# A change to a kernel

A Trainium2 kernel in raw Bass. Each change is traced through the code before it is run; then its result is given, and at the end why.

## The inputs

From the reference program:

~~~python
D_MODEL = 1024
BATCH = 1
SEQ = 256
DEPTH = 1
SSD_EXPAND = 2
D_INNER = SSD_EXPAND * D_MODEL
SSD_HEAD_DIM = 64
SSD_HEADS = D_INNER // SSD_HEAD_DIM
SSD_GROUPS = 8
SSD_STATE = 128
SSD_CONV = 5
SSD_CHUNK = 128
CONV_DIM = D_INNER + 2 * SSD_GROUPS * SSD_STATE
ATTN_HEAD_DIM = 64
ATTN_Q_HEADS = D_MODEL // ATTN_HEAD_DIM
ATTN_KV_HEADS = 4
ATTN_WIDTH = ATTN_Q_HEADS * ATTN_HEAD_DIM
KV_WIDTH = ATTN_KV_HEADS * ATTN_HEAD_DIM
WINDOW = 128
BLOCK = 128
N_BUCKETS = 32
MAX_DISTANCE = 128
D_FF = 4 * D_MODEL
EPS = 1e-6
IN_SPLITS = (D_INNER, CONV_DIM, 2 * SSD_HEADS, ATTN_WIDTH, KV_WIDTH, KV_WIDTH, 2 * D_MODEL)
N_IN = sum(IN_SPLITS)
GRID_W = 64
N_HEADS = 8
HEAD_DIM = 64
ATTN_WIDTH_2 = N_HEADS * HEAD_DIM
CONV_WIDTH = D_MODEL // 2
CONV_K = 3
WIN_ROWS_MAX = 8
WIN_COLS = 16
Q_COL_BLOCK = 16
KEY_COL_SPAN = 32
D_FF_2 = 4 * D_MODEL
NEG_INF = -1e30
PROJ_SPLITS = [ATTN_WIDTH_2, ATTN_WIDTH_2, ATTN_WIDTH_2, CONV_WIDTH, CONV_WIDTH, CONV_WIDTH, D_MODEL]
def setup_inputs(seed=0):
    out = dict(first_inputs(seed))
    for name, value in second_inputs(seed + 1).items():
        if name != "x":
            out[name + "_2"] = value
    return out
def setup_inputs(seed=0):
    import zlib
    import numpy as np
    out = dict(_drawn_inputs(seed))
    spreads = {}
    factors = {'attn_sink': 8.0,
     'norm1_g_2': 4.884,
     'q_norm_g_2': 64.0,
     'k_norm_g_2': 64.0,
     'norm2_g_2': 35.408,
     'rpb_2': 8.0}
    for name, (base, spread) in spreads.items():
        noise = np.random.default_rng([zlib.crc32(name.encode()), seed]).standard_normal(out[name].shape)
        drawn = base * np.exp(spread * noise) if base else spread * noise
        out[name] = __import__('jax').numpy.asarray(drawn.astype(out[name].dtype))
    for name, factor in factors.items():
        out[name] = (out[name] * factor).astype(out[name].dtype)
    return out
~~~

## The kernel

This version passes the check below. Parts that the changes do not touch are left out, as marked.

~~~python
import math
from contextlib import ExitStack
import concourse.bass as bass
from concourse import mybir
F32 = mybir.dt.float32
F32R = mybir.dt.float32r
I32 = mybir.dt.int32
ALU = mybir.AluOpType
ACT = mybir.ActivationFunctionType
AX_X = mybir.AxisListType.X
P = 128
TOK = 256
RT = TOK // P
D = 1024
EPS = 1e-6
NEG = -1e30
D_INNER = 2048
HEADS = 32
GROUPS = 8
PER_GROUP = HEADS // GROUPS
GW = D_INNER // GROUPS
# ... lines 22 to 64 left out
PARAMS = [
    ("ident", P), ("gain", 32), ("flip", P), ("tri", 4 * P), ("ssd_gain", 16), ("conv_w", 5 * 32), ("conv_b", 32),
# ... lines 67 to 72 left out
PARAM_COLS = sum(w for _, w in PARAMS)
# ... lines 74 to 96 left out
def build(nc, w_stream, w_dt, x_in, params_in, table_in, onehot_in, gate_bias_in, post_in, rpb_in,
# ... lines 98 to 100 left out
    with ctx:
        base = (nc.sbuf_base + 31) // 32 * 32
        def at(name, shape, offset, dt=F32):
            return nc.alloc_sbuf_tensor_at(name, shape, dt, offset=base + offset)
# ... lines 105 to 117 left out
        tri = param("tri").rearrange("p (m k) -> p m k", m=4)
# ... lines 119 to 135 left out
        neg_sink = scratch("neg_sink", [P, Q_HEADS])
        dt = scratch("dt", [P, RT, 2 * HEADS])
        adt = scratch("adt", [P, RT, 2 * HEADS])
        sums = scratch("sums", [P, 4, HEADS])
        ssq = scratch("ssq", [P, 4])
        root = scratch("root", [P, 2])
        rstd = scratch("rstd", [P, 2])
        row_scale = scratch("row_scale", [P, 3, 2])
        soft = scratch("soft", [P, 2, 6, 4])
        gstat = scratch("gstat", [P, 3, RT * GROUPS])
        hstat = scratch("hstat", [P, 3, 2 * RT * HEADS2])
        y_off = scratch("y_off", [P, RT, GW])
        junk = at("junk", [P, GW], 157760)
        assert top[0] <= 83968, top[0]
        ht_hi = at("ht_hi", [P, 8, TOK], 83968, F32R)
        ht_lo = at("ht_lo", [P, 8, TOK], 92160, F32R)
        ot_hi = at("ot_hi", [P, 8, TOK], 100352, F32R)
        ot_lo = at("ot_lo", [P, 8, TOK], 108544, F32R)
        x = at("x", [P, RT, D], 100352)
        g_post = at("g_post", [P, 2, D], 108544)
        bc = at("bc", [P, 16, TOK], 116736)
        btok = at("btok", [P, RT, 1024], 133120)
        conv_in = [at(f"conv_in{i}", [P, 4, XROW], 141376 + 8256 * i) for i in range(2)]
        conv_acc = [at(f"conv_acc{i}", [P, 4, TOK], 141376 + 8256 * i + 4160) for i in range(2)]
        xtok = at("xtok", [P, RT, D_INNER], 159584)
        dtw = at("dtw", [P, 6, RT, 2 * HEADS], 159584)
        dt_feat = at("dt_feat", [P, TOK], 162656)
        x_first = at("x_first", [P, RT, D], 116736)
        bias1 = at("bias1", [P, Q_HEADS, BIAS_W], 175968)
        q_t = at("q_t", [P, 8, TOK], 200544)
        k_t = at("k_t", [P, 2, TOK], 208736)
        v_tok = at("v_tok", [P, RT, 256], 210784)
        logit1 = [at(f"logit1_{i}", [P, 4, TOK], 116736 + 4096 * i) for i in range(2)]
        prob_t1 = [at(f"prob_t1_{i}", [P, RT, 4, P], 124928 + 4096 * i) for i in range(2)]
        onehot = at("onehot", [33, REL_W], 133120)
        table = at("table", [33, Q_HEADS], 135168)
# ... lines 172 to 182 stand in the diff
        ndt_wide = at("ndt_wide", [P, 4, 4, HEADS], 184160)
        cum_hi = at("cum_hi", [P, 4, P], 178016, F32R)
        cum_lo = at("cum_lo", [P, 4, P], 180064)
        cum_sign = at("cum_sign", [P, 4, P], 182112)
        cum = at("cum", [P, 4, P], 198496)
        cum_l = [at("cum_l0", [P, 2, PER_GROUP, P], 194400, F32R), at("cum_l1", [P, 2, PER_GROUP, P], 202592, F32R)]
        cum_s = [at("cum_s0", [P, 4, P], 206688, F32R), at("cum_s1", [P, 4, P], 155712, F32R)]
        state = at("state", [P, 2, GW], 208736)
        x_state = at("x_state", [P, 2, GW], 210784)
        yt_hi = at("yt_hi", [P, 16, TOK], 116736, F32R)
        yt_lo = at("yt_lo", [P, 16, TOK], 133120, F32R)
        ff_hi = at("ff_hi", [P, 32, TOK], 116736, F32R)
        ff_lo = at("ff_lo", [P, 32, TOK], 149504, F32R)
        hn = at("hn", [P, RT, D], 198656)
        ff_tmp = [at(f"ff_tmp{i}", [P, 512], 206848 + 2048 * i) for i in range(2)]
        square_out = [at(f"square_out{i}", [P, 512], 206848 + 2048 * i) for i in range(2)]
        qk2 = at("qk2", [P, RT, 1024], 116736)
        v2 = at("v2", [P, RT, 512], 124928)
        qk2_t = at("qk2_t", [P, 8, TOK], 129024)
        cb2 = at("cb2", [P, 4, TOK], 137216)
        cc2 = at("cc2", [P, 4, TOK], 141312)
        acc2 = at("acc2", [P, 4, TOK], 145408)
        z2 = at("z2", [P, 4, XROW2], 149504)
        co_hi = at("co_hi", [P, 4, TOK], 153664, F32R)
        co_lo = at("co_lo", [P, 4, TOK], 157760, F32R)
        logit2 = [at(f"logit2_{i}", [P, 4, TOK], 161856 + 4096 * i) for i in range(2)]
        prob_t2 = [at(f"prob_t2_{i}", [P, RT, 4, P], 170048 + 4096 * i) for i in range(2)]
        bias2 = at("bias2", [P, RT, HEADS2, TOK], 178240)
        gates2 = at("gates2", [P, RT, 2 * D], 194624)
        o2_hi = at("o2_hi", [P, 4, TOK], 108544, F32R)
        o2_lo = at("o2_lo", [P, 4, TOK], 112640, F32R)
        scale_wide = at("scale_wide", [P, RT, P], 198656)
        scale_row = at("scale_row", [P, 2, TOK], 199680)
        ps = ctx.enter_context(nc.psum_tensor("ps", [P, 8, 512], F32))
        def sem(name):
            return ctx.enter_context(nc.semaphore(name))
# ... lines 219 to 233 left out
        conv_tap0, conv_tapped, conv_silu = sem("conv_tap0"), sem("conv_tapped"), sem("conv_silu")
        inverse_ready, ndt_ready = sem("inverse_ready"), sem("ndt_ready")
        decay_scaled, far_ready, x_state_ready = sem("decay_scaled"), sem("far_ready"), sem("x_state_ready")
# ... lines 237 to 254 left out
        def ready(eng, key):
            eng.wait_ge(*where[key][2])
        def emptied(eng, key):
            eng.wait_ge(drained[where[key][0]], where[key][1] + 1)
        def drain_of(key):
            return drained[where[key][0]], 1
# ... lines 261 to 264 left out
        def _(pe):
# ... lines 266 to 553 left out
            def conv_turn(c):
                pe.wait_ge(conv_silu, c + 1)
# ... lines 556 to 563 left out
            def decay_sums():
                claim("sums", 7)
                pe.wait_ge(adt_ready, 1)
                for i, (m, c, d) in enumerate(((1, 0, 1), (0, 1, 0), (3, 1, 1), (2, 0, 0))):
                    ins = pe.matmul(ps[:, 7, i * HEADS:i * HEADS + HEADS], tri[:, m],
                                    adt[:, c, d * HEADS:d * HEADS + HEADS], start=True, stop=True)
                ins.then_inc(*fill_of("sums"))
            def ssd_diagonal(g):
                claim(("y", g), 4)
                pe.wait_ge(decay_scaled, 2 * (g + 1))
                for c in range(RT):
                    for h in range(PER_GROUP):
                        o = c * GW + h * HD
                        f = g * GW + h * HD
                        ins = pe.matmul(ps[:, 4, o:o + HD], decay[g % 2][c][:, h, :], xtok[:, c, f:f + HD],
# ... lines 579 to 587 left out
            def ssd_decay(g, c):
                pe.wait_ge(cum_s_ready, g + 1)
                if g == 0 and c == 0:
                    pe.wait_ge(far_ready, 1)
                for d in range(2):
                    key = ("decay", g, c, d)
# ... lines 594 to 596 left out
                    pe.matmul(ps[:, 5 + d, :], unit[:, :], far[:, d].unsqueeze(1).to_broadcast([P, PER_GROUP, P]),
                              start=False, stop=True).then_inc(*fill_of(key))
            def cumulate():
                claim("cum", 5)
                pe.wait_ge(adt_wide_ready, 1)
                for u in range(4):
                    pe.matmul(ps[:, 5, u * P:u * P + P], adt_wide[:, u].rearrange("p q h -> p (q h)"),
                              tri[:, u % 2], start=True, stop=False)
# ... lines 605 to 607 left out
            def ssd_cb(g):
                claim(("cb", g), 7)
# ... lines 610 to 612 left out
                ins.then_inc(*fill_of(("cb", g)))
# ... lines 614 to 620 left out
            def ssd_between(s):
                if 0 <= s - 26 < GROUPS:
                    ssd_decay(s - 26, 1)
                if 0 <= s - 27 < GROUPS:
# ... lines 625 to 629 left out
            for s in range(SLOTS):
# ... lines 631 to 685 left out
                if 0 <= s - 25 < GROUPS:
                    if s == 25:
                        pe.wait_ge(conv_silu, 8)
# ... lines 689 to 731 left out
        def _(sp):
# ... lines 733 to 754 left out
        def _(act):
# ... lines 756 to 760 left out
            def split_hi(s):
# ... lines 762 to 766 left out
                act.activation(split_home(s)[0][:, 0:width(s)], raw[s % RAW_RING][:, 0:width(s)],
                               ACT.Copy).then_inc(hi_ready, 1)
# ... lines 769 to 781 left out
            def turned_hi_gain(name, j, dest, column):
                ready(act, (name, j))
                for i in range(2):
                    ins = act.activation(dest[:, 2 * j + i, :],
                                         ps[:, bank((name, j)), i * TOK:i * TOK + TOK],
                                         ACT.Copy, scale=column(2 * j + i))
                ins.then_inc(turned_hi, 1)
            def mix_hi(j):
                for q in range(4):
                    ready(act, (f"mix{j}", q))
                    act.activation(ht_hi[:, 2 * q:2 * q + 2, :],
                                   ps[:, bank((f"mix{j}", q)), :].rearrange("p (a b) -> p a b", a=2),
                                   ACT.Copy).then_inc(turned_hi, 1)
# ... lines 795 to 802 left out
            def norm2_hi(r):
                for k in range(2):
                    ready(act, ("norm2", r, k))
                    for i in range(4):
                        f = 4 * k + i
                        ins = act.activation(ht_hi[:, f, r * P:r * P + P],
                                             ps[:, bank(("norm2", r, k)), i * P:i * P + P],
                                             ACT.Copy, scale=gain[:, 2, f:f + 1])
# ... lines 811 to 820 left out
            def decay_exps(g, c):
                for d, dest in enumerate((decay[g % 2][c], decay_back[c])):
                    key = ("decay", g, c, d)
                    ready(act, key)
                    if d == 0 and g >= 2:
                        ready(act, ("y", g - 2))
                    if d == 1 and g:
                        act.wait_ge(decay_scaled, 2 * g - 1 + c)
                    act.activation(dest[:, :, :], ps[:, 5 + d, :].rearrange("p (h l) -> p h l", h=PER_GROUP),
                                   ACT.Exp).then_inc(*drain_of(key))
            def values_hi(a):
                r, tile = a // 4, 2 * (a % 4)
                ready(act, ("a1o", a))
                act.activation(ot_hi[:, tile:tile + 2, r * P:r * P + P],
                               ps[:, 7, 0:2 * P].rearrange("p (h i) -> p h i", h=2),
                               ACT.Copy).then_inc(ot_hi_ready, 1)
            def prob_out(name, a, half, prob_t):
                key = (name + "p", a, half)
                ready(act, key)
                act.activation(prob_t[a % 2][:, :, 2 * half:2 * half + 2, :],
                               ps[:, 6 + half, :].rearrange("p (j h i) -> p j h i", j=2, h=2),
                               ACT.Copy).then_inc(*drain_of(key))
            def feed_forward(name, c):
                first = 8 * (name == "mi2") + c
                for half in range(2):
                    key = (name, c, half)
                    ready(act, key)
                    if c or name == "mi2":
                        act.wait_ge(ff_ready, 2 * first - 1 + half)
                    act.activation(ff_tmp[half][:, :], ps[:, bank(key), :], ACT.Relu).then_inc(*drain_of(key))
                for half in range(2):
                    act.wait_ge(square_ready, 2 * first + half + 1)
                    act.activation(ff_hi[:, 4 * c + 2 * half:4 * c + 2 * half + 2, :],
                                   ff_tmp[half][:, :].rearrange("p (a b) -> p a b", a=2),
                                   ACT.Copy).then_inc(ff_hi_ready, 1)
            norm(0, x_first)
            take_root(1)
            split_hi(0)
            act.wait_ge(first_params_landed, 16)
            for j in range(4):
# ... lines 861 to 866 stand in the diff
                if s == S_Q2 - 2:
                    split_hi(S_Q2 + 1)
                name, form, chunk, part, opens, closes = slots[s]
                if s == 0:
                    ready(act, "rel")
                    act.activation(rel_row[:, :], ps[0:Q_HEADS, 4, :], ACT.Copy).then_inc(*drain_of("rel"))
                if s == 1:
                    act.wait_ge(params_landed, 16)
                    act.activation(a_pos[:, :], param("a_log"), ACT.Exp).then_inc(a_ready, 1)
                if name == "q" and closes:
                    for half in range(2):
                        ready(act, ("q", chunk, half))
                        f = 4 * chunk + 2 * half
                        act.activation(q_t[:, f:f + 2, ::-1],
                                       ps[:, bank(("q", chunk, half)), :].rearrange("p (a b) -> p a b", a=2),
                                       ACT.Copy).then_inc(*drain_of(("q", chunk, half)))
                if name == "kv" and closes:
                    for half, dest in enumerate((k_t, v_tok)):
                        ready(act, ("kv", 0, half))
                        act.activation(dest[:, :, :],
                                       ps[:, bank(("kv", 0, half)), :].rearrange("p (a b) -> p a b", a=2),
                                       ACT.Copy).then_inc(*drain_of(("kv", 0, half)))
                if s == S_DT + 1:
                    act.wait_ge(dt_neg, 1)
                    act.activation(dtw[:, 2], dtw[:, 1], ACT.Exp).then_inc(dt_exp, 1)
                if s >= 11 and (s - 11) % 2 == 0 and (s - 11) // 2 < 8:
                    c = (s - 11) // 2
                    act.wait_ge(conv_tapped, 4 * (c + 1))
                    if c == 4:
                        ready(act, ("a1o", 7))
                    dest = conv_acc[c % 2][:, :, :] if c < 4 else bc[:, 4 * (c - 4):4 * (c - 4) + 4, :]
                    act.activation(dest, conv_acc[c % 2][:, :, :], ACT.Silu).then_inc(conv_silu, 1)
                if 0 <= s - 10 < 8 and s % 2:
                    values_hi(s - 10)
                if s >= 11 and (s - 11) % 2 == 0 and (s - 11) // 2 < 6:
                    c = (s - 11) // 2
# ... lines 903 to 907 left out
                    act.activation(dest, ps[:, 4, :], ACT.Copy).then_inc(*drain_of(("turn", c, 0)))
                if s == 9:
                    ready(act, "sums")
                    act.activation(sums[:, :, :], ps[:, 7, 0:4 * HEADS].rearrange("p (a b) -> p a b", a=4),
                                   ACT.Exp).then_inc(*drain_of("sums"))
                if 0 <= s - 8 < 8:
                    exps(s - 8, logit1, 0, True)
                if name == "xbc" and closes:
                    c = chunk
                    k = c % 2
                    if c == 0:
                        act.wait_ge(pads_zero, 1)
                    if c >= 2:
                        act.wait_ge(conv_tapped, 4 * (c - 1))
                        if c - 2 < 4:
                            ready(act, ("turn", c - 2, 1))
                    for half in range(2):
                        key = ("xbc", c, half)
                        ready(act, key)
                        act.activation(conv_in[k][:, 2 * half:2 * half + 2, PAD:PAD + TOK],
                                       ps[:, bank(key), :].rearrange("p (a b) -> p a b", a=2),
                                       ACT.Copy).then_inc(*drain_of(key))
                    if 0 <= s - 10 < 8:
                        values_hi(s - 10)
                    for i in range(4):
                        if i % 2 == 0:
                            emptied(act, ("xbc", c, i // 2))
                        f = 4 * c + i
                        act.activation(conv_acc[k][:, i, :], conv_in[k][:, i, PAD:PAD + TOK], ACT.Identity,
                                       scale=conv_w[:, 2, f:f + 1], bias=conv_b[:, f:f + 1]).then_inc(conv_tap0, 1)
                if 0 <= s - 9 < 8:
                    prob_out("a1", s - 9, 0, prob_t1)
                    prob_out("a1", s - 9, 1, prob_t1)
                if s == 18:
                    ready(act, "cum")
                    act.activation(cum_hi[:, :, :], ps[:, 5, :].rearrange("p (u l) -> p u l", u=4),
                                   ACT.Copy).then_inc(cum_hi_ready, 1)
                if 0 <= s - 28 < GROUPS:
                    g = s - 28
                    act.wait_ge(gated, g + 1)
                    for c in range(RT):
                        if g or c:
                            act.wait_ge(gsq_ready, 2 * g + c)
# ... lines 951 to 965 stand in the diff
                    act.activation(state[:, :, :], ps[:, 7, :].rearrange("p (a b) -> p a b", a=2),
                                   ACT.Copy).then_inc(*drain_of(key))
                if name == "z" and closes:
                    for r in range(RT):
                        key = ("z", chunk, r)
                        ready(act, key)
                        act.activation(zg[:, r, chunk * 512:chunk * 512 + 512], ps[:, bank(key), :],
                                       ACT.Silu).then_inc(*drain_of(key))
                if s == 35:
                    act.wait_ge(gmean_ready, 1)
                    act.activation(gstat[:, 2, :], gstat[:, 1, :], ACT.Sqrt).then_inc(groot_ready, 1)
                if s == S_GATE + 7:
                    for c in range(4):
                        for r in range(RT):
                            emptied(act, ("gate", c, r))
                    act.activation(gates[:, :, :], gates[:, :, :], ACT.Sigmoid).then_inc(gate_ready, 1)
                if 36 <= s < 40:
                    for j in range(2 * (s - 36), 2 * (s - 36) + 2):
                        turned_hi_gain("yt", j, yt_hi, lambda f: ssd_gain[:, f:f + 1])
                if s == S_WO - 1:
                    mix_hi(0)
                if s == S_MI - 1:
                    act.preload_act_table(ACT.Sqrt)
                    for r in range(RT):
                        post_squares("wo", r, 2, 2)
                    for j in range(4):
                        turned_hi_gain("norm1", j, ht_hi, lambda f: gain[:, 1, f:f + 1])
                if s == S_MI:
                    norm(1, x)
                    take_root(4)
                if name in ("mi", "mi2") and closes:
                    feed_forward(name, chunk)
                if s == S_Q2 - 1:
                    act.preload_act_table(ACT.Sqrt)
                    for r in range(RT):
                        post_squares("mo", r, 8, 5)
# ... lines 1002 to 1005 left out
                if name in ("q2", "k2") and closes:
# ... lines 1007 to 1009 left out
                    for r in range(RT):
# ... lines 1011 to 1013 left out
                        link(act.activation(qk2[:, r, part_of * 512:part_of * 512 + 512],
                                            ps[:, bank(key), :], ACT.Copy, scale=scale))
                        if part_of or r:
                            act.wait_ge(hsum_ready, 2 * part_of + r)
                        act.activation(ff_tmp[0][:, :], ps[:, bank(key), :],
                                       ACT.Square, scale=scale).then_inc(*drain_of(key))
# ... lines 1020 to 1022 left out
                if name == "v2" and closes:
                    for r in range(RT):
                        ready(act, ("v2", 0, r))
                        act.activation(v2[:, r, :], ps[:, bank(("v2", 0, r)), :],
                                       ACT.Copy, scale=row_scale[:, 0, r:r + 1]).then_inc(*drain_of(("v2", 0, r)))
                if s == 93:
                    for j in range(4):
                        key = ("qk", j)
                        ready(act, key)
                        act.activation(qk2_t[:, 2 * j:2 * j + 2, ::-1 if j < 2 else 1],
                                       ps[:, bank(key), :].rearrange("p (a b) -> p a b", a=2),
                                       ACT.Copy, scale=qk_gain[:, j // 2:j // 2 + 1]).then_inc(*drain_of(key))
                if 0 <= s - 95 < 4:
                    exps(s - 95, logit2, 8, False)
                if 0 <= s - 97 < 4:
# ... lines 1038 to 1040 left out
                    act.activation(o2_hi[:, 2 * g:2 * g + 2, r * P:r * P + P],
                                   ps[:, 7, 0:2 * P].rearrange("p (h i) -> p h i", h=2),
                                   ACT.Copy).then_inc(ot_hi_ready, 1)
# ... lines 1044 to 1046 left out
                if s == S_CH2 + 2:
                    emptied(act, ("ch2", 0, 0)), emptied(act, ("ch2", 0, 1))
                    for i in range(4):
                        act.activation(acc2[:, i, :], z2[:, i, 1:1 + TOK], ACT.Copy,
                                       scale=conv_w2[:, 1, i:i + 1]).then_inc(tap2_ready, 1)
                if s == S_CH2 + 4:
                    act.wait_ge(conv2_ready, 1)
                    act.activation(co_hi[:, :, :], acc2[:, :, :], ACT.Copy).then_inc(co_hi_ready, 1)
                if name == "g2" and closes:
                    for r in range(RT):
# ... lines 1057 to 1061 left out
                        act.activation(gates2[:, r, chunk * 512:chunk * 512 + 512], ps[:, bank(key), :],
                                       ACT.Sigmoid, scale=row_scale[:, 0, r:r + 1]).then_inc(*drain_of(key))
# ... lines 1064 to 1074 left out
        def _(dve):
# ... lines 1076 to 1106 left out
            def turned_lo_gain(name, j, hi, lo, column):
# ... lines 1108 to 1114 left out
                ins.then_inc(*drain_of((name, j)))
            def mix_lo(j):
                for q in range(4):
# ... lines 1118 to 1120 left out
                    dve.tensor_tensor(ht_lo[:, 2 * q:2 * q + 2, :],
                                      ps[:, bank(key), :].rearrange("p (a b) -> p a b", a=2),
                                      ht_hi[:, 2 * q:2 * q + 2, :].bitcast(F32),
                                      ALU.subtract).then_inc(*drain_of(key))
            def post_norm(name, which, r):
                row = slice(r, r + 1)
                for n in range(2):
# ... lines 1128 to 1135 left out
                    dve.tensor_tensor(hn[:, r, cols], ps[:, 2 * n + r, :], g_post[:, which, cols],
                                      ALU.mult).then_inc(*drain_of((name, n, r)))
# ... lines 1138 to 1147 left out
            def norm2_lo(r):
                for k in range(2):
# ... lines 1150 to 1158 left out
                    ins.then_inc(*drain_of(key))
            def add_residual(name):
                for r in range(RT):
                    for n in range(2):
# ... lines 1163 to 1170 left out
                        ins.then_inc(*drain_of((name, n, r)))
            def softmax_max(name, a, logit, bias, sink):
# ... lines 1173 to 1175 left out
                for half in range(2):
                    key = (name + "s", a, half)
                    ready(dve, key)
                    dve.scalar_tensor_tensor(logit[k][:, 2 * half:2 * half + 2, :],
                                             ps[:, 4 + half, :].rearrange("p (h j) -> p h j", h=2),
                                             HD ** -0.5, bias(half), ALU.mult,
                                             ALU.add).then_inc(*drain_of(key))
# ... lines 1183 to 1192 left out
            def values_lo(a):
                r, tiles = a // 4, slice(2 * (a % 4), 2 * (a % 4) + 2)
                dve.wait_ge(ot_hi_ready, a + 1)
                dve.tensor_tensor(ot_lo[:, tiles, r * P:r * P + P],
                                  ps[:, 7, 0:2 * P].rearrange("p (h i) -> p h i", h=2),
                                  ot_hi[:, tiles, r * P:r * P + P].bitcast(F32),
                                  ALU.subtract).then_inc(*drain_of(("a1o", a)))
# ... lines 1200 to 1269 left out
            def ssd_weigh(g, c):
                emptied(dve, ("decay", g, c, 0)), emptied(dve, ("decay", g, c, 1))
                w = decay[g % 2][c]
                link(dve.tensor_tensor(w[:, :, :], w[:, :, :], decay_back[c][:, :, :], ALU.add))
                if c == 0:
                    emptied(dve, ("cb", g))
                dve.tensor_tensor(w[:, :, :], w[:, :, :],
                                  cb[:, c, :].unsqueeze(1).to_broadcast([P, PER_GROUP, P]),
                                  ALU.mult).then_inc(decay_scaled, 1)
            def ssd_gate(g):
# ... lines 1280 to 1282 left out
                for c in range(RT):
                    v = xtok[:, c, cols].rearrange("p (h d) -> p h d", h=PER_GROUP)
# ... lines 1285 to 1287 left out
                for i in range(RT):
                    ins = dve.tensor_tensor(y_off[:, i].rearrange("p (h d) -> p h d", h=PER_GROUP),
                                            ps[:, 7, i * GW:i * GW + GW].rearrange("p (h d) -> p h d", h=PER_GROUP),
                                            per_head(sums[:, i, 4 * g:4 * g + 4], 4), ALU.mult)
                ins.then_inc(*drain_of(("off", g)))
                dve.tensor_tensor(xtok[:, :, cols], ps[:, 4, :].rearrange("p (c f) -> p c f", c=2),
                                  xtok[:, :, cols], ALU.add).then_inc(*drain_of(("y", g)))
# ... lines 1295 to 1301 left out
            def decay_tables():
                dve.wait_ge(cum_hi_ready, 1)
                dve.tensor_tensor(cum_lo[:, :, :], ps[:, 5, :].rearrange("p (u l) -> p u l", u=4),
                                  cum_hi[:, :, :].bitcast(F32), ALU.subtract).then_inc(*drain_of("cum"))
# ... lines 1306 to 1309 left out
                for c in range(RT):
                    for j in range(PER_GROUP):
                        ins = dve.tensor_scalar(cum_l[c][:, :, j, :], cum[:, 2 * c:2 * c + 2, :],
                                                quad[:, 2 + j:3 + j], quad[:, 6 + j:7 + j], ALU.mult, ALU.add)
                ins.then_inc(tables_ready, 1)
            def feed_forward(name, c):
                first = 8 * (name == "mi2") + c
                for half in range(2):
                    emptied(dve, (name, c, half))
                    dve.tensor_tensor(ff_tmp[half][:, :], ff_tmp[half][:, :], ff_tmp[half][:, :],
                                      ALU.mult).then_inc(square_ready, 1)
                for half in range(2):
                    dve.wait_ge(ff_hi_ready, 2 * first + half + 1)
                    f = 4 * c + 2 * half
                    dve.tensor_tensor(ff_lo[:, f:f + 2, :], ff_tmp[half][:, :].rearrange("p (a b) -> p a b", a=2),
                                      ff_hi[:, f:f + 2, :].bitcast(F32), ALU.subtract).then_inc(ff_ready, 1)
            def mix(j, dest, first, second):
                for r in range(RT):
                    for n in range(2):
                        a = dest[:, r, n * 512:n * 512 + 512]
                        b = dest[:, r, D + n * 512:D + n * 512 + 512]
                        key = (second, n, r)
                        ready(dve, key)
                        own, other = (a, b) if j == 0 else (b, a)
                        dve.tensor_tensor(own, ps[:, 2 * n + r, :], own, ALU.mult).then_inc(*drain_of(key))
                        emptied(dve, key)
                        emptied(dve, (first, n, r))
                        dve.tensor_tensor(a, a, b, ALU.add).then_inc(mixed_ready, 1)
            def gate_first(name, dest, half):
                for n in range(2):
                    for r in range(RT):
                        ready(dve, (name, n, r))
                        v = dest[:, r, half * D + n * 512:half * D + n * 512 + 512]
                        dve.tensor_tensor(v, ps[:, 2 * n + r, :], v, ALU.mult).then_inc(*drain_of((name, n, r)))
            norm_first(x_first)
            split_lo(0)
            dve.wait_ge(first_params_landed, 16)
            for j in range(4):
# ... lines 1348 to 1353 stand in the diff
                if s == S_Q2 - 2:
                    split_lo(S_Q2 + 1)
                name, form, chunk, part, opens, closes = slots[s]
                if s == 0:
                    dve.wait_ge(params_landed, 16)
                    dve.tensor_scalar(neg_sink[:, :], param("sink"), -1.0, None, ALU.mult)
                if s == S_DT:
                    ready(dve, "dt")
                    dve.tensor_copy(dt_feat[0:64, :], ps[0:64, bank("dt"), 0:TOK]).then_inc(*drain_of("dt"))
                if s == S_DT + 1:
                    ready(dve, "dt_turn")
                    for r in range(RT):
                        ins = dve.tensor_tensor(dtw[:, 0, r], ps[:, 6, r * 64:r * 64 + 64],
                                                param("dt_bias"), ALU.add)
                    ins.then_inc(*drain_of("dt_turn"))
                    emptied(dve, "dt_turn")
                    dve.scalar_tensor_tensor(dtw[:, 1], dtw[:, 0], -1.0, dtw[:, 0], ALU.mult,
                                             ALU.min).then_inc(dt_neg, 1)
                if s == S_DT + 2:
                    softplus()
                    minus_log_dt()
                if 0 <= s - 10 < 8:
                    values_lo(s - 10)
                if s >= 11 and (s - 11) % 2 == 0 and (s - 11) // 2 < 6:
                    c = (s - 11) // 2
                    ready(dve, ("turn", c, 1))
                    dest = xtok[:, 1, c * 512:c * 512 + 512] if c < 4 else \
                        btok[:, 1, (c - 4) * 512:(c - 4) * 512 + 512]
                    dve.tensor_copy(dest, ps[:, 5, :]).then_inc(*drain_of(("turn", c, 1)))
                if s >= 9 and (s - 9) % 2 == 0 and (s - 9) // 2 < 8:
                    conv_taps((s - 9) // 2, (0, 1))
                if s >= 10 and (s - 10) % 2 == 0 and (s - 10) // 2 < 8:
                    conv_taps((s - 10) // 2, (2, 3))
                if 0 <= s - 8 < 8:
                    softmax_divide(s - 8, logit1, 0, True)
                if 0 <= s - 7 < 8:
                    a = s - 7
                    r, u = a // 4, a % 4
                    head = 8 * (u // 2) + 2 * (u % 2)
                    if a == 0:
                        dve.wait_ge(bias1_landed, 16)
                    at0 = P * (1 - r)
                    softmax_max("a1", a, logit1,
                                lambda e: bias1[:, head + 4 * e:head + 4 * e + 2, at0:at0 + TOK],
                                neg_sink[:, 4 * u:4 * u + 4])
                if s == 10:
                    emptied(dve, "sums")
                    for i in range(2):
                        ins = dve.tensor_tensor(sums[:, 2 + i, :], sums[:, 2 + i, :],
                                                dt[:, 1 - i, (1 - i) * HEADS:(1 - i) * HEADS + HEADS], ALU.mult)
                    ins.then_inc(state_scaled, 1)
                if s == 16:
                    dve.tensor_copy(adt_wide[:, :, :, :], adt[:, :, :].rearrange("p c (d h) -> p (c d) h", d=2)
                                    .unsqueeze(2).to_broadcast([P, 4, 4, HEADS]))
                    dve.memset(ndt_wide[:, :, 0:2, :], 0.0)
                    dve.tensor_copy(ndt_wide[:, :, 2:4, :], ndt[:, :, :].rearrange("p c (d h) -> p (c d) h", d=2)
# ... lines 1410 to 1417 stand in the diff
                    ssd_weigh(s - 26, 1)
                if name == "gate" and closes:
                    if chunk == 0:
                        dve.wait_ge(gate_bias_landed, 32)
                    if chunk == 1:
                        dve.wait_ge(gate_bias_rest, 32)
                    for r in range(RT):
                        key = ("gate", chunk, r)
                        ready(dve, key)
                        v = gates[:, r, chunk * 512:chunk * 512 + 512]
                        dve.tensor_tensor(v, ps[:, bank(key), :], v, ALU.add).then_inc(*drain_of(key))
                if s == 35:
                    dve.wait_ge(gsq_ready, 16)
                    mean(GW, gstat[:, 1, :], gstat[:, 0, :]).then_inc(gmean_ready, 1)
                    dve.wait_ge(groot_ready, 1)
                    link(dve.reciprocal(gstat[:, 1, :], gstat[:, 2, :]))
                    for g in range(GROUPS):
                        for c in range(RT):
                            v = xtok[:, c, g * GW:g * GW + GW]
                            ins = dve.tensor_scalar(v, v, gstat[:, 1, 2 * g + c:2 * g + c + 1], None, ALU.mult)
                        ins.then_inc(y_normed, 1)
                if 36 <= s < 40:
                    for j in range(2 * (s - 36), 2 * (s - 36) + 2):
                        turned_lo_gain("yt", j, yt_hi, yt_lo, lambda f: ssd_gain[:, f:f + 1])
                if s == S_SO - 1:
                    dve.wait_ge(gate_ready, 1)
                    gate_first("ao", gates, 1)
                if s == S_WO - 1:
                    mix(0, gates, "ao", "so")
                    mix_lo(0)
                if s == S_MI - 1:
                    dve.wait_ge(post_landed, 48)
                    for r in range(RT):
                        post_norm("wo", 0, r)
                    for j in range(4):
                        turned_lo_gain("norm1", j, ht_hi, ht_lo, lambda f: gain[:, 1, f:f + 1])
                if s == S_MI:
                    norm_scale()
                if name in ("mi", "mi2") and closes:
                    feed_forward(name, chunk)
# ... lines 1458 to 1467 left out
                if s == S_Q2 + 1:
                    ready(dve, "scale")
                    dve.tensor_copy(scale_row[:, 0, :], ps[:, 4, 0:TOK]).then_inc(*drain_of("scale"))
                    emptied(dve, "scale")
                    link(dve.tensor_tensor(scale_row[:, 1, :], scale_row[:, 0, :], scale_row[:, 0, :], ALU.mult))
                if name in ("cb2", "cc2") and closes:
                    dest, power = (cb2, 0) if name == "cb2" else (cc2, 1)
                    for half in range(2):
                        key = (name, 0, half)
                        ready(dve, key)
                        dve.tensor_tensor(dest[:, 2 * half:2 * half + 2, :],
                                          ps[:, bank(key), :].rearrange("p (a b) -> p a b", a=2),
                                          scale_row[:, power, :].unsqueeze(1).to_broadcast([P, 2, TOK]),
                                          ALU.mult).then_inc(*drain_of(key))
# ... lines 1482 to 1500 left out
                if 0 <= s - 97 < 4:
# ... lines 1502 to 1504 left out
                    dve.tensor_tensor(o2_lo[:, 2 * g:2 * g + 2, r * P:r * P + P],
                                      ps[:, 7, 0:2 * P].rearrange("p (h i) -> p h i", h=2),
                                      o2_hi[:, 2 * g:2 * g + 2, r * P:r * P + P].bitcast(F32),
                                      ALU.subtract).then_inc(*drain_of(("a2o", a)))
# ... lines 1509 to 1517 left out
                if name == "ch2" and closes:
                    emptied(dve, ("cc2", 0, 0)), emptied(dve, ("cc2", 0, 1))
                    dve.wait_ge(pads_zero, 2)
                    for half in range(2):
# ... lines 1522 to 1524 left out
                        dve.tensor_tensor(z2[:, f, 1:1 + TOK],
                                          ps[:, bank(key), :].rearrange("p (a b) -> p a b", a=2),
                                          cc2[:, f, :], ALU.mult).then_inc(*drain_of(key))
# ... lines 1528 to 1559 left out
        def _(pool):
# ... lines 1561 to 1567 left out
            pool.memset(table[32:33, :], 1.0).then_inc(row_one, 1)
            pool.wait_ge(row_one, 1)
            for i in range(2):
                for edge in (0, PAD + TOK):
                    ins = pool.memset(conv_in[i][:, :, edge:edge + PAD], 0.0)
            ins.then_inc(pads_zero, 1)
            emptied(pool, "rel")
            pool.dma_start(rel_scratch, rel_row[:, :]).then_inc(rel_saved, 16)
            pool.wait_ge(rel_saved, 16)
            pool.dma_start(bias1[:, :, :], bass.AP(tensor=rel_scratch.tensor, offset=0,
                                                   ap=[[1, P], [REL_W, Q_HEADS], [1, BIAS_W]])
                           ).then_inc(bias1_landed, 16)
            def state_inputs(g):
                if g:
                    ready(pool, ("state", g - 1))
                for i in range(RT):
                    pool.tensor_tensor(x_state[:, i, :].rearrange("p (h d) -> p h d", h=4),
                                       xtok[:, 1 - i, g * GW:g * GW + GW].rearrange("p (h d) -> p h d", h=4),
                                       sums[:, 2 + i, 4 * g:4 * g + 4].unsqueeze(2).to_broadcast([P, 4, HD]),
                                       ALU.mult).then_inc(x_state_ready, 1)
            def decay_rows(g):
                if g >= 2:
                    ready(pool, ("decay", g - 2, 1, 0))
                pool.tensor_scalar(cum_s[g % 2][:, :, :], cum[:, :, :], quad[:, 10 + g:11 + g],
                                   quad[:, 18 + g:19 + g], ALU.mult, ALU.add).then_inc(cum_s_ready, 1)
            def softmax_times(a):
                pool.wait_ge(inverse_ready, a + 1)
                k = a % 2
                pool.tensor_tensor(logit1[k][:, :, :], logit1[k][:, :, :],
                                   soft[:, k, 5, :].unsqueeze(2).to_broadcast([P, 4, TOK]),
                                   ALU.mult).then_inc(prob_ready, 1)
            pool.wait_ge(params_landed, 16)
            pool.tensor_copy(unit[:, :], ident)
            for s in range(8, 24):
                if s < 16:
                    softmax_times(s - 8)
# ... lines 1604 to 1610 stand in the diff
                emptied(pool, ("turn", c, 0)), emptied(pool, ("turn", c, 1))
            for g in range(GROUPS):
                state_inputs(g)
                if g == 0:
                    for r in range(RT):
                        pool.dma_start(gates[:, r, 0:512], gate_bias_in[0:512].partition_broadcast(P)
                                       ).then_inc(gate_bias_landed, 16)
                if g + 1 < GROUPS:
                    decay_rows(g + 1)
            pool.wait_ge(cum_s_ready, GROUPS)
            ready(pool, ("decay", GROUPS - 1, 1, 0))
            for r in range(RT):
                pool.dma_start(gates[:, r, 512:], gate_bias_in[512:].partition_broadcast(P)
                               ).then_inc(gate_bias_rest, 16)
            pool.wait_ge(piece_done, S_SO)
            pool.dma_start(x[:, :, :], x_in.rearrange("(r p) n -> p r n", p=P)).then_inc(post_landed, 16)
            for i in range(2):
                pool.dma_start(g_post[:, i, :], post_in[i].partition_broadcast(P)).then_inc(post_landed, 16)
            pool.wait_ge(piece_done, S_Q2)
            for z in (0, 1 + TOK):
                ins = pool.memset(z2[:, :, z:z + 1], 0.0)
            ins.then_inc(pads_zero, 1)
            count = 0
            for row in range(4):
                for row2 in range(4):
                    at0 = (row2 - row + 7) * RPB_COLS + 15 - (GRID_W - 1)
                    rows = slice((1 - row % 2) * GRID_W, (2 - row % 2) * GRID_W)
                    pool.dma_start(
                        bias2[rows, row // 2, :,
                              row2 * GRID_W:row2 * GRID_W + GRID_W],
                        bass.AP(tensor=rpb_in.tensor, offset=at0,
                                ap=[[1, GRID_W], [RPB_ROWS * RPB_COLS, HEADS2], [1, GRID_W]])
                    ).then_inc(bias2_landed, 16)
                    count += 16
            pool.wait_ge(bias2_landed, count)
            for r in range(RT):
                v = bias2[:, r, :, :].rearrange("p h (a b) -> p (h a) b", b=GRID_W)
                pool.tensor_tensor(v, v, mask2.unsqueeze(1).to_broadcast([P, 4 * HEADS2, GRID_W]),
                                   ALU.add).then_inc(bias2_masked, 1)
def packed(inputs):
# ... lines 1651 to 1680 left out
    at = np.arange(P)
# ... lines 1682 to 1685 left out
    par = {
        "ident": np.eye(P), "flip": np.eye(P)[::-1], "tri": np.concatenate([k <= l, k >= l, k > l, k < l], 1),
# ... lines 1688 to 1695 left out
        "mask2": np.where((cols >= first) & (cols < first + 16), 0.0, NEG),
    }
    q, head = at // HEADS, at % HEADS
    place = head[:, None] % PER_GROUP == np.arange(PER_GROUP)[None]
    group = head[:, None] // PER_GROUP == np.arange(GROUPS)[None]
# ... lines 1701 to 1706 left out
    far = 8 + (np.log((np.maximum(dist, 1) / 8).astype(np.float32)) / np.float32(np.log(16.0)) * 8).astype(np.int32)
    bucket = np.where(rel > 0, 16, 0) + np.where(dist < 8, dist, np.minimum(far, 15))
    onehot = np.zeros((33, REL_W), np.float32)
    onehot[bucket, np.arange(REL_W)] = 1.0
    onehot[32] = np.where(dist > 128, NEG, 0.0)
# ... lines 1712 to 1730 left out
~~~

## The check

Each version is built for the chip and then run in the instruction-level simulator with its race detector on. The run must end, and the outputs must be finite and agree with the reference within bounds. A version can fail by a data race, a semaphore race, a deadlock, NaN or inf, wrong values, a read of memory that it has not written, or a refusal by the build. The simulator fills memory that was never written with NaN and refuses most reads of bytes that still belong to an earlier tile.

## Change 1, to the kernel above

~~~diff
--- before.py
+++ after.py
@@ -172,11 +172,11 @@
         rel_row = at("rel_row", [Q_HEADS, REL_W], 137216)
         zg = at("zg", [P, RT, D_INNER], 175968)
         gates = at("gates", [P, RT, 2 * D], 192352)
-        decay = [[at(f"decay{i}_{c}", [P, PER_GROUP, P], 141376 + 4096 * i + 2048 * c) for c in range(RT)]
+        decay = [[at(f"decay{i}_{c}", [P, PER_GROUP, P], 142400 + 4096 * i + 2048 * c) for c in range(RT)]
                  for i in range(2)]
-        decay_back = [at(f"decay_back{c}", [P, PER_GROUP, P], 149568 + 2048 * c) for c in range(RT)]
-        cb = at("cb", [P, RT, P], 153664)
-        far = at("far", [P, 2, P], 154688, F32R)
+        decay_back = [at(f"decay_back{c}", [P, PER_GROUP, P], 150592 + 2048 * c) for c in range(RT)]
+        cb = at("cb", [P, RT, P], 154688)
+        far = at("far", [P, 2, P], 141376, F32R)
         ndt = at("ndt", [P, RT, 2 * HEADS], 158272)
         unit = at("unit", [P, P], 158784, F32R)
         adt_wide = at("adt_wide", [P, 4, 4, HEADS], 175968)
@@ -861,6 +861,15 @@
                 turned_hi_gain("norm0", j, ht_hi, lambda f: gain[:, 0, f:f + 1])
             split_hi(1)
             for s in range(SLOTS):
+                if 0 <= s - 26 < GROUPS:
+                    g = s - 26
+                    key = ("cb", g)
+                    ready(act, key)
+                    if g:
+                        act.wait_ge(decay_scaled, 2 * g)
+                    act.activation(cb[:, :, :], ps[:, 7, 0:2 * P].rearrange("p (c l) -> p c l", c=2),
+                                   ACT.Copy).then_inc(*drain_of(key))
+                    decay_exps(g, 0)
                 late = s in (S_MI - 1, S_MI2 - 1)
                 if s + AHEAD < SLOTS and s != S_Q2 - 1 and not late:
                     split_hi(s + AHEAD)
@@ -951,15 +960,7 @@
                         act.activation(junk[:, :], xtok[:, c, g * GW:g * GW + GW], ACT.Square,
                                        accum_out=gstat[:, 0, 2 * g + c:2 * g + c + 1]).then_inc(gsq_ready, 1)
                 if 0 <= s - 26 < GROUPS:
-                    g = s - 26
-                    key = ("cb", g)
-                    ready(act, key)
-                    if g:
-                        act.wait_ge(decay_scaled, 2 * g)
-                    act.activation(cb[:, :, :], ps[:, 7, 0:2 * P].rearrange("p (c l) -> p c l", c=2),
-                                   ACT.Copy).then_inc(*drain_of(key))
-                    decay_exps(g, 0)
-                    decay_exps(g, 1)
+                    decay_exps(s - 26, 1)
                 if 0 <= s - 27 < GROUPS:
                     key = ("state", s - 27)
                     ready(act, key)
@@ -1348,6 +1349,8 @@
                 turned_lo_gain("norm0", j, ht_hi, ht_lo, lambda f: gain[:, 0, f:f + 1])
             split_lo(1)
             for s in range(SLOTS):
+                if 0 <= s - 26 < GROUPS:
+                    ssd_weigh(s - 26, 0)
                 late = s in (S_WO - 1, S_MI - 1, S_WO2 - 1, S_MI2 - 1)
                 if s + AHEAD < SLOTS and s != S_Q2 - 1 and not late:
                     split_lo(s + AHEAD)
@@ -1410,8 +1413,6 @@
                                     .unsqueeze(2).to_broadcast([P, 4, 2, HEADS])).then_inc(adt_wide_ready, 1)
                 if s == 18:
                     decay_tables()
-                if 0 <= s - 26 < GROUPS:
-                    ssd_weigh(s - 26, 0)
                 if 0 <= s - 27 < GROUPS:
                     ssd_gate(s - 27)
                 if 0 <= s - 26 < GROUPS:
@@ -1604,7 +1605,7 @@
                 if s == 20:
                     pool.wait_ge(tables_ready, 1)
                     decay_rows(0)
-            pool.wait_ge(conv_silu, 8)
+            pool.wait_ge(conv_silu, 7)
             pool.tensor_scalar(far[:, :, :], tri[:, 2:4], NEG, None, ALU.mult).then_inc(far_ready, 1)
             pool.wait_ge(state_scaled, 1)
             for c in range(6):
~~~

### Trace

1. The diff, hunk by hunk.
 - Layout: `decay` moves from 141376 to 142400, `decay_back` from 149568 to 150592, `cb` from 153664 to 154688, `far` from 154688 to 141376.
 - ACT, top of slot: for s in 26..33, the `cb` copy out of bank 7 and `decay_exps(g, 0)` now come before `split_hi`.
 - ACT, old place: only `decay_exps(s - 26, 1)` remains.
 - DVE, top of slot: `ssd_weigh(s - 26, 0)` is added before `split_lo`.
 - DVE, old place: that call is removed.
 - Pool: the wait before `far` drops from `conv_silu >= 8` to `conv_silu >= 7`.

2. Byte extents of the new layout. `far` is 2*128*4 = 1024 bytes: 141376..142400. `decay[i][c]` is 4*128*4 = 2048 bytes: 142400, 144448, 146496, 148544, ending 150592. `decay_back`: 150592..154688. `cb` is 2*128*4 = 1024: 154688..155712. `cum_s[1]` starts at 155712 and is 2048 long. So the same span 141376..155712 is permuted with no gap or overlap. Closed.

3. What lay there before. `conv_in0` starts at 141376, [P, 4, XROW]; `conv_acc0` starts at 141376+4160 = 145536 and runs 4096 bytes to 149632. 4160 bytes over 4 rows of fp32 gives XROW at most 260, which is TOK plus two pads of 2. `conv_in0` is 141376..145536. `conv_in1` starts at 149632 and ends 153792; `conv_acc1` is 153792..157888. `btok` is 133120 + 2*1024*4 = 141312, below `far`. Old `far` at 154688..155712 lay in `conv_acc1`; new `far` lies in `conv_in0`, rows 0.

4. Is `conv_silu >= 7` enough for `far`? Chunk c uses buffer k = c % 2. Chunks 0,2,4,6 use `conv_in0`; chunk 7 uses buffer 1. Silu c waits `conv_tapped, 4 * (c + 1)`, then increments `conv_silu`. Value 7 means silu of c=6 has completed, and it began after `conv_tapped` 28. Taps of chunk 6 read `conv_in0`; if each chunk posts four tap increments, 28 covers chunk 6's taps. The body of `conv_taps` is left out; the wait `conv_tapped, 4*(c-1)` before `conv_in[k]` is rewritten for c is the same relation: chunk c-2 done at 4*(c-1). The printed lines agree on four per chunk. ACT's own tap0 reads of `conv_in0` for chunk 6 precede the tapped increments through `conv_tap0`.

5. Other readers of the pair `conv_in0` and `conv_acc0`: the turns. `ready(act, ("turn", c - 2, 1))` for c-2 < 4 guards the rewrite of `conv_acc[k]`, which the PE transposes of chunk c-2 read. Turns exist for c < 6, and c=4,5 come from `bc`, as the silu destination is `bc` for c >= 4. So chunk 6 has no turn; chunk 4's turn reads `bc`. Turn 2 reads `conv_acc0`, which `far` does not touch. Pool also waits, in the loop of `emptied(pool, ("turn", c, 0))`, but that follows `far`. Closed by chunk 6 having `conv_tapped` 28 behind `conv_silu` 7.

6. Can semaphore counts reach 7 early? `conv_silu` is incremented by ACT alone in order, one per chunk, so 7 means chunk 6.

7. Pool pads: `conv_in` edges are memset by Pool itself, and ACT waits `pads_zero` before the first read, so Pool's earlier writes are complete long before.

8. PE's read of `far`: `ssd_decay(0, 0)` waits `far_ready`, with `far` written after silu 7. The first decay matmul on PE is after `conv_silu >= 8` at s == 25. `decay_exps` writing `decay[0][0]` at 142400..144448 (`conv_in0`) and `decay[0][1]`, 144448..146496 (`conv_in0` and `conv_acc0`), comes at s=26 after ready("decay"), which follows PE's `conv_silu` 8. `decay_back` 150592..154688 lies in `conv_in1` and `conv_acc1`: chunk 7's taps are done at silu 8. `cb` 154688..155712 lies in `conv_acc1`: ACT's copy at s=26 waits `ready(("cb",0))`. The silu of c=7 is read by ACT at s = 11+14 = 25, and PE's cb matmul reads `bc`, later than the wait at s==25, so silu 8 is complete. `ssd_cb` at s - 25 is the apparent branch with that wait. Closed for `cb`.

9. New order in ACT. At slot 26 the top block needs `cb` g=0 and `decay(0,0,d)`. PE side: `if 0 <= s - 25` holds the wait and probably `ssd_cb(s-25)` and `ssd_decay(s-25, 0)`; these lines are 689 on, left out. `ssd_between` does `ssd_decay(s - 26, 1)` inside slot s. If PE issues the cb and c=0 decay at the end of slot 25, ACT at the top of 26 needs nothing from PE slot 26. PE slot 25 depends on splits for slot 25, issued AHEAD slots earlier. No cycle follows from those.

10. Bank and tile reuse in ACT. `decay_exps(g,0)` with d=1, g>0 waits `decay_scaled >= 2g-1`, from `ssd_weigh(g-1, 0)`, which is DVE top of slot s-1. d=0, g >= 2 waits ready ("y", g-2): `ssd_diagonal(g-2)`, PE, which waits `decay_scaled >= 2(g-1)`, from DVE's `ssd_weigh(g-2,1)`, slot s-2. PE runs it in slot (g-2)+27 = s-1 or so if it sits with the `s - 27` lines; at s that is slot 25+g at the earliest. The ACT `cb` rewrite waits `decay_scaled >= 2g`, both weighs of g-1, DVE slot s-1. All earlier slots.

11. Does ACT now stall on something that itself waits for ACT slot s-1 work? DVE slot s-1 includes `ssd_gate(g-2)` and `ssd_weigh(g-1,1)`, the latter needing ACT `decay_exps(g-1,1)` of slot s-1, already issued. `ssd_gate(s-28)` in that slot needs the y and off fills. PE's off depends on the state drained by ACT: `("state", s - 27)` in ACT slot s, at its old place. For DVE slot s-1's gate(g-2), the state needed is g-2, drained by ACT in slot (g-2)+27 = s-1. Earlier than the top of s. No cycle.

12. DVE top: `ssd_weigh(g,0)` waits `emptied(decay g,0,*)` and `emptied(cb,g)`, all in ACT's top block of the same slot, before `split_hi`. ACT's top block needs no DVE work of slot s. `decay_scaled` order stays weigh(g,0), weigh(g,1), so counts hold. `ssd_gate(g-1)` still lies between; at g, weigh(g,0) writes `decay[g%2][0]`, which ACT already guarded.

13. Bank 7 order: cb, state and off share it. Claim order is fixed by PE; the ACT top needs cb(g) filled, so cb(g)'s claim waits the previous user of bank 7. If that is off(g-2), drained by DVE gate(g-2) in slot s-1, or state(g-2), ACT slot s-1, it closes. Were it state(g-1) or off(g-1), ACT and DVE slot s would be required after the top: a cycle. `ssd_cb` under the s - 25 branch of slot 25+g, with state and off for g-1 at s - 27 in slot 26+g, puts cb(g) first. The same for banks 5 and 6: decay(g,0) comes after decay(g-1,1), drained in ACT slot s-1. Lines 614 to 629 and 689 on are only partly printed.

14. Weighing. The riskiest new access is Pool's write of `far` over `conv_in0` at `conv_silu` 7, closed by `act.wait_ge(conv_tapped, 4 * (c + 1))` for c=6. The remaining doubt is the hidden PE order, where a deadlock would show. The early reduced wait matches the relocated `far`, and the forecast is a pass.

Verdict before the run: it passes the check (chance of passing: 77 in 100).

### Result

The version read memory that it had not written, or went out of bounds.

~~~text
RuntimeError: Attempt to read data for sbuf tensor conv_acc1_86 (id: 43) accessed memory that's potentially conflicting with
  - cum_s1_123 (line 104, 
~~~

## Trying a fix

The message says that a read of `conv_acc1` meets bytes now claimed by `cum_s1`; it is cut after "line 104," and does not show the reading instruction. `conv_acc1` starts at 141376 + 8256 + 4160 = 153792 and ends at 157888. `cum_s1` covers 155712..157760, inside it. Chunk 7 uses this buffer until its Silu raises `conv_silu` to 8. Pool used to wait for 8 before `far`, and that wait also ordered the later `decay_rows(1)`, which writes `cum_s[1]`. With the wait at 7, Pool can pass `state_inputs(0)` and write it while chunk 7 is live. The repair must restore 8 before that write. Inside `decay_rows` it leaves `far` at 7. Pool's other early writes, `x_state` and the first `gates` columns, lie outside both convolution buffers.

~~~diff
--- before.py
+++ after.py
@@ -1588,4 +1588,6 @@
                                        ALU.mult).then_inc(x_state_ready, 1)
             def decay_rows(g):
+                if g == 1:
+                    pool.wait_ge(conv_silu, 8)
                 if g >= 2:
                     ready(pool, ("decay", g - 2, 1, 0))
~~~

Silu 8 follows `conv_tapped` 32 and is the last use of `conv_acc1`, so the first write of `cum_s[1]` then finds it dead. `decay_rows(0)` stays unguarded, as it must at s == 20. The new wait needs only ACT's slot 25, and the kernel before the change waited for the same count earlier, so it should add no cycle. No count or space total changes. The remaining risk is the partly hidden PE order against the moved ACT and DVE work. Chance of passing: 84 in 100.

The patched version passed the check.

The run confirms that the added wait ends the reported fault and that the moved ACT and DVE work runs through; the patched version was not run on a chip. It cures the fault, gives up no hunk, and lets `state_inputs(0)` and the first gate-bias DMAs precede count 8. "as it must" is false: `cum_s[0]` lies outside both convolution buffers and needs no wait for count 8, but one there would only delay it and the Pool work behind it, `far` included. Directly before `decay_rows(g + 1)` would also do.

## Why change 1 failed

A wait on an in-order engine guards everything behind it. Before the change, Pool's one wait covered both `far` and the later rows. The others do not reach chunk 7: `state_scaled` is raised in slot 10, and the turns end at c = 5. The Trainium skill's architecture overview calls unsynchronised access to one memory a real hazard, so a chip could mix up the data too (not run).

The trace in hindsight. Step 4 went wrong in its question: "Is `conv_silu >= 7` enough for `far`?" It tested the lowered wait only against the instruction directly behind it. The answer for `far` holds, because chunk 6 is the last user of `conv_in0`. The Pool lines after it were not followed.

Step 2 had printed where `cum_s[1]` starts, and step 3 the extent of `conv_acc1`, but the two were never put together. Following Pool onward would have reached `if g + 1 < GROUPS:` and the call below it at g = 0. Step 5 met the turn waits behind `far` and did not ask what came after them.

Step 14 called the `far` write the riskiest access and left a deadlock as the remaining doubt. That write was safe, and the patched version ran to its end without a deadlock.

To carry over. When a change lowers a wait on an in-order engine, check every later instruction of that engine that relied on the old count until another wait covers it, comparing byte ranges of differently named tensors, and not only the instruction next to the wait.
